# A change to a kernel

A Trainium2 kernel in raw Bass. Each change is traced through the code before it is run; then its result is given, and at the end why.

## The inputs

From the reference program:

~~~python
D_MODEL = 1024
BATCH = 1
SEQ = 512
DEPTH = 1
CHUNK = 64
GROUP_W = 512
N_GROUPS = 3
D_MIX = N_GROUPS * GROUP_W
H_A = 4
DH_A = GROUP_W // H_A
CONV_K = 4
POOL_WINDOWS = (2, 4, 8, 16)
N_POOL = len(POOL_WINDOWS)
DC_B = GROUP_W // N_POOL
H_C = 4
DH_C = GROUP_W // H_C
N_MEM = 256
EPS = 1e-6
_SIZES = (2 * GROUP_W, GROUP_W, GROUP_W, GROUP_W, 2 * H_A, GROUP_W, GROUP_W, GROUP_W, GROUP_W)
N_IN = sum(_SIZES)
_OFFS = tuple(int(v) for v in np.cumsum(_SIZES)[:-1])
SG_CHUNK = 128
SG_WIDTH = D_MODEL
SG_GROUPS = 8
SG_GROUP_DIM = SG_WIDTH // SG_GROUPS
GLA_HEADS = 4
GLA_KEY_DIM = D_MODEL // 2
GLA_VAL_DIM = D_MODEL
GLA_HEAD_K = GLA_KEY_DIM // GLA_HEADS
GLA_HEAD_V = GLA_VAL_DIM // GLA_HEADS
GLA_GATE_RANK = 16
GLA_GATE_TEMP = 16.0
GLA_CHUNK = 64
D_FF = 4 * D_MODEL
LN_EPS = 1e-5
DEEPNORM_ALPHA = (2.0 * DEPTH) ** 0.25
DEEPNORM_BETA = (8.0 * DEPTH) ** -0.25
D_IN = sum(SPLITS)
SPLIT_POINTS = [int(s) for s in np.cumsum(SPLITS)[:-1]]
def setup_inputs(seed=0):
    out = dict(first_inputs(seed))
    for name, value in second_inputs(seed + 1).items():
        if name != "x":
            out[name + "_2"] = value
    return out
def setup_inputs(seed=0):
    import zlib
    import numpy as np
    out = dict(_drawn_inputs(seed))
    spreads = {}
    factors = {'conv_b': 8.0,
     'mem_norm_g': 8.0,
     'b_in_2': 6.169,
     'sg_ln_g_2': 53.465,
     'sg_ln_b_2': 200.0,
     'sg_b_s_2': 6.223,
     'gla_w_gate2_2': 3.219,
     'gla_b_gate_2': 7.963,
     'gla_norm_g_2': 6.806,
     'ln1_b_2': 2.818,
     'ln2_b_2': 2.738,
     'pool_scale': 2.736,
     'mlstm_norm_g': 2.744}
    for name, (base, spread) in spreads.items():
        noise = np.random.default_rng([zlib.crc32(name.encode()), seed]).standard_normal(out[name].shape)
        drawn = base * np.exp(spread * noise) if base else spread * noise
        out[name] = __import__('jax').numpy.asarray(drawn.astype(out[name].dtype))
    for name, factor in factors.items():
        out[name] = (out[name] * factor).astype(out[name].dtype)
    return out
~~~

## The kernel

This version passes the check below. Parts that the changes do not touch are left out, as marked.

~~~python
import numpy as np
P = 128
S = 512
D = 1024
TT = S // P
KC = D // P
NMEM = 256
MT = NMEM // P
H = 4
GW = 512
RMS_EPS = 1e-6
LN_EPS = 1e-5
SCALE = float(P) ** -0.5
ALPHA = 2.0 ** 0.25
TEMP = 16
THIN = 16
STACK = 6 * THIN
LEVELS = 7
# ... lines 19 to 25 stand in the diff
PRODUCTS = 7 * QUADS
M1, M5, M6, M4, M3, M7, M2 = range(7)
VO = (M1, M2, M5, M3, M6, M7, M4)
VO_BANK = {M1: 2, M2: 2, M5: 4, M3: 4, M6: 6, M7: 6, M4: 2}
VO_FIRST = {M1: M2, M5: M3, M6: M7}
VO_LOADS, VO_ADDS = (2, 4, 0, 0), (6, 2, 0, 0)
VO_LEFT = (M5, M3, M6, M7)
VO_HALVES = (M5, M6, M4)
V1, V5, V6, V4, V3, V7, V2_ = (7 + m for m in (M1, M5, M6, M4, M3, M7, M2))
M_BANK = {M1: 2, M5: 4, M6: 6, M4: 0, M3: 4, M7: 6, M2: 2}
LN2_ORDER = (2, 3, 0, 1)
PAIRS = 8
P1, P5, P6, P2, P7, P3, P4 = range(7)
FF1_PRODUCTS = 7 * (PAIRS - 1)
FF1_SLOTS = 5
def block_list(a):
    w_in, w_kv, w_out = a["w_in"][0], a["w_mem_kv"][0], a["w_out"][0]
    w_in2, w_out2, w_ff1 = a["w_in_2"][0], a["w_out_2"][0], a["w_ff1_2"][0]
    def chunks(w):
        return w.rearrange("(k p) n -> p k n", p=P)
    blocks = []
    def fm(name, w, c0, width):
        for c in range(c0, c0 + width, 256):
            blocks.append(("fm", name, chunks(w)[:, :, c:c + 256]))
    def tm(name, w, c0, width, groups):
        for c in range(c0, c0 + width, 512):
            for g in groups:
                blocks.append(("tm", name, chunks(w)[:, 4 * g:4 * g + 4, c:c + 512]))
    fm("km", w_kv, 0, GW)
    tm("vm", w_kv, GW, GW, (0, 1))
# ... lines 56 to 75 left out
    return blocks
def two_blocks(nc, a, out, x1_spill, m_spill):
# ... lines 78 to 85 left out
    blocks = block_list(a)
    steps = {}
    for n, (_, name, _) in enumerate(blocks):
        steps.setdefault(name, []).append(n)
    first = {name: of[0] for name, of in steps.items()}
    def name_of(n):
        return blocks[n][1], steps[blocks[n][1]].index(n)
    base = 16512
    top = [base]
    def at(name, shape, offset, dt=f32):
        return nc.alloc_sbuf_tensor_at(name, shape, dt, offset=offset)
# ... lines 97 to 101 left out
    RAW = [place(f"w_raw{i}", [P, 2048]) for i in range(2)]
    WH = [place(f"w_hi{i}", [P, 2048], f32r) for i in range(2)]
    WL = [place(f"w_lo{i}", [P, 2048], f32r) for i in range(2)]
# ... lines 105 to 109 left out
    A = top[0]
# ... lines 111 to 142 left out
    WH.append(at("w_hi2", [P, 2048], A + 40 * K1, f32r))
    WL.append(at("w_lo2", [P, 2048], A + 48 * K1, f32r))
# ... lines 145 to 159 left out
    LF2 = at("log_f2", [P, TT, S], XS)
    EE = at("decay", [P, H * S], XS)
    KDTH = at("k_dec_t_hi", [P, H, TT, P], XS, f32r)
    KDTL = at("k_dec_t_lo", [P, H, TT, P], XS + 16 * K1, f32r)
    QE = at("q_decayed", [P, H * S], XS + 8 * K1)
    QEC = at("q_decayed_right_halves", [P, H * S // 2], XS + 8 * K1)
    KE = at("k_decayed", [P, H * S], XS + 16 * K1)
    SC = at("gla_scores", [P, H * TT, P], XS + 24 * K1)
    SCL = at("gla_scores_lo", [P, H, TT, P], XS + 24 * K1, f32r)
    RES = at("residual", [P, TT, D], A)
    XN = at("x_normed", [P, TT, D], A + 16 * K1)
    Y = at("y", [P, 12, S], A + 16 * K1)
    QK = at("qk", [P, 8, S], A + 40 * K1)
    V = at("v_and_ones", [P, TT, H, P + 1], A + 56 * K1)
    O = at("o_gate", [P, TT, GW], A + 64 * K1 + 64)
    KM = at("k_mem", [P, H, NMEM], A + 72 * K1 + 64)
    VM = at("v_mem", [P, MT, GW], A + 76 * K1 + 64)
# ... lines 177 to 182 stand in the diff
                                  ("lo", (XS + 4 * K1, XS + 12 * K1, XS + 12 * K1, A + 84 * K1))))
    FG = at("final_g_all", [P, D], A + 80 * K1 + 64)
    WG2 = at("w_gate2_repeated", [STACK, S], A + 84 * K1 + 64)
    PROB = [at(f"probs{i}", [P, H, NMEM], A + 56 * K1 + 4 * K1 * i) for i in range(2)]
    UP = at("u_padded", [P, 4, PAD + S], A + 40 * K1)
    PW = [at(f"pool_sum{i}", [P, PAD + S], A + 49 * K1 + 2560 * i) for i in range(2)]
    POOLW = at("pool_w_sb", [P, 4, P], A + 64 * K1)
    SINK = at("squares_sink", [P, D], A + 68 * K1)
    U = at("u_gelu", [P, KC, S], A)
    WSR = at("w_s_by_source", [P, 8, P], A)
    Q2 = at("q2", [P, H * S], A + 16 * K1)
    K2 = at("k2", [P, H * S], A + 24 * K1)
    CUM = at("cum", [P, H * S], A + 32 * K1)
    V2 = at("v2", [P, TT, D], A + 40 * K1)
    V2H = at("v2_hi", [P, TT, D], A + 16 * K1, f32r)
    V2L = at("v2_lo", [P, TT, D], A + 40 * K1, f32r)
    SCH = at("gla_scores_hi", [P, H, TT, P], A + 32 * K1, f32r)
# ... lines 200 to 204 left out
    BS = at("b_s_all", [P, 8, P], A + 76 * K1)
# ... lines 206 to 228 left out
    MH = [WH[0], at("w_hi3", [P, 2048], XS, f32r), WH[1]]
    ML_ = [WL[0], at("w_lo3", [P, 2048], XS + 8 * K1, f32r), WL[1]]
    MRAW = [at("w_raw2", [P, 2048], TURNED), RAW[0], RAW[1], at("w_raw3", [P, 2048], TURNED + 8 * K1)]
# ... lines 232 to 234 left out
    MH += [at(f"w_hi{i}", [P, 2048], A + o * K1, f32r) for i, o in ((4, 16), (5, 48))]
    ML_ += [at(f"w_lo{i}", [P, 2048], A + o * K1, f32r) for i, o in ((4, 32), (5, 64))]
# ... lines 237 to 244 left out
    with ctx:
        bank = [ctx.enter_context(nc.psum_tensor(f"bank{b}", [P, 512], f32)) for b in range(8)]
        def sem(name):
            return ctx.enter_context(nc.semaphore(name))
        w_loaded = [sem(f"w_loaded{i}") for i in range(2)]
        w_hi, w_lo, w_used = sem("w_hi_done"), sem("w_lo_done"), sem("w_block_used")
        w0_loaded, w1_loaded = [sem(f"w_block0_quarter{i}_loaded") for i in range(2)], sem("w_block1_first_half_loaded")
        w_half_hi = sem("w_block1_to_4_first_half_hi")
        w0_hi, w0_lo = sem("w_block0_first_quarter_and_second_half_hi"), sem("w_block0_to_4_early_parts_lo")
        own_lo = sem("w_lo_done_by_gpsimd")
        quad_raw = [sem(f"w_quadrants{s}_loaded") for s in range(QUADS)]
        quad_sum = [sem(f"w_quadrants{s}_summed") for s in range(QUADS)]
        hidden_diff, hidden_sums = sem("hidden_differences"), sem("hidden_sums")
        up_raw = [[sem(f"w_ff1_quadrant{k}{n}_loaded") for n in range(2)] for k in range(2)]
        w2_loaded, w2_hi, w2_lo = sem("w_ff1_block1_loaded"), sem("w_ff1_block1_hi"), sem("w_ff1_block1_lo")
        up_sum, up_hi, up_lo = sem("w_ff1_sums"), sem("w_ff1_hi"), sem("w_ff1_lo")
        h1_hi, h1_lo, left_sum, left_hi_done, left_lo_done = (sem(s) for s in ("h1_t_hi", "h1_t_lo", "h1_sums", "h1_sums_hi", "h1_sums_lo"))
        ff1_product, part_copied, parts_added, last_relu = (sem("ff1_" + s) for s in
                                                            ("product_done", "part_copied", "parts_added", "last_quadrant_relu"))
        ff1_relu = sem("ff1_relu")
        x_hi, x_lo = sem("x_hi_done"), sem("x_lo_done")
        bank_full = [sem(f"bank_full{b}") for b in range(8)]
        bank_free = [sem(f"bank_free{b}") for b in range(8)]
        ident_in, columns_in, tables_in, thin_in, fg_wg2_in = (
            sem(s + "_in") for s in ("ident", "columns", "tables_and_masks", "thin", "fg_and_wg2"))
        thin_hi, thin_lo = sem("thin_hi"), sem("thin_lo")
# ... lines 271 to 278 stand in the diff
        memt_in, mem_lo = [sem(f"mem_t_in{i}") for i in range(3)], sem("mem_t_lo")
        mem_diagonals, vm_scaled, ws_masked = (sem(s) for s in ("mem_diagonals", "vm_scaled", "w_s_masked"))
        x_normed, t_hi = (sem(s) for s in ("x_normed", "turned_hi"))
        softplus_done, logf_done, g_done, m_done, floor_done = (sem(s) for s in
                                                                ("softplus_done", "logf_done", "g_done", "m_done", "floor_done"))
        conv_first, qk_done = sem("conv_first_tap"), sem("qk_done")
        ml_arg, ml_exp, ml_ss, ml_h = sem("mlstm_arg"), sem("mlstm_exp"), sem("mlstm_ss"), sem("mlstm_h_done")
        max_done, probs_done = sem("softmax_max"), sem("probs_normed")
        pooled, yb_done, x1_done = sem("pooled"), sem("yb_done"), sem("x1_done")
        lg_min, lg_softplus = sem("logit_min"), sem("logit_softplus")
        lv_arg, lv_exp, lv_qk = sem("level_arg"), sem("level_exp"), sem("level_operands")
        av_gelu, v_centered, vhat_done, ga_sig, gb_sig = (sem(s) for s in
                                                          ("av_gelu", "v_centered", "vhat_done", "ga_sigmoid", "gb_sigmoid"))
        qc_exp, qcum_done, kd_arg, kd_exp, kd_done, etot_done = (sem("gla_" + s) for s in
                                                                ("qcum_exp", "qcum", "kdec_arg", "kdec_exp", "kdec", "exp_total"))
        kdt_hi, chunk_hi, chunk_lo = sem("gla_kdec_t_hi"), sem("gla_chunk_hi"), sem("gla_chunk_lo")
        m_ready = sem("m_ready")
        vo_hi, vo_lo = (sem("w_vo_" + s) for s in ("hi", "lo"))
# ... lines 297 to 299 left out
        centered = sem("ln_centered")
        ln_var, h1_done, h2_done, f1_done = sem("ln_var"), sem("h1_done"), sem("h2_done"), sem("f1_done")
        pool_chain, dve_chain, act_chain = sem("pool_chain"), sem("dve_chain"), sem("act_chain")
        block = ctx.enter_context(nc.Block())
        turn, uses, block_done = {}, [0] * 8, {}
        def full(eng, key):
            b, u = turn[key]
            eng.wait_ge(bank_full[b], u + 1)
            return bank[b]
        def free(ins, key):
            ins.then_inc(bank_free[turn[key][0]], 1)
        def drained(eng, key):
            b, u = turn[key]
            eng.wait_ge(bank_free[b], u + 1)
        def quarters(t):
            return t.rearrange("p (a b) -> p a b", a=4)
        def slot_of(n):
            return 2 if n - 1 in PAIRED else n % 2
# ... lines 318 to 323 stand in the diff
        HI_0, LO_0 = len(blocks), len(blocks) - 1
        assert ff1_0 % 2 == 0
        WO, WO2 = first["w_out"], first["w_out2"]
        WO_GROUPS = (0, 2, 1)
        GATES = first["q"]
        TURN_X = {3: (0, 1, 2, 3), 4: (4, 5, 6, 7)}
        ML = first["z_a"]
        AT = ML + 4
        Q = first["q2"]
        LOW = Q
        LV = first["a_v"]
        GO = LV + 2 * LEVELS
        SG = first["a_u"] + 4
        OWN = {WO + 5: 2, WO2 + 3: 3}
        PAIRED = tuple(OWN)
        MID = (3, ML, GO - 1, GO + 2)
        VO_AFTER = {GATES: (M1,), GATES + 1: (M2, M5), GATES + 2: (M3, M6), GATES + 3: (M7, M4),
# ... lines 341 to 344 left out
        def four_chunks(t):
            return t[:, :].rearrange("p (k c) -> p k c", k=4)
# ... lines 347 to 379 left out
        def vo_slot(i):
# ... lines 381 to 383 left out
            return WH[s], WL[s]
# ... lines 385 to 399 left out
        def up_raw_tile(k, n):
            return RAW[n][:, 1024 * k:1024 * (k + 1)].rearrange("p (c f) -> p c f", c=4)
# ... lines 402 to 420 left out
        def _(pe):
# ... lines 422 to 434 left out
            def fm_block(n, xh, xl, between=None, chunk_ready=None):
                wh, wlo = weights(n, (WH, WL))
                pe.wait_ge(w_lo, n + 1)
# ... lines 438 to 450 left out
            def vo_product(i, between=None):
                wh, wl = (four_chunks(t) for t in vo_slot(i))
# ... lines 453 to 483 left out
            def fm_block_by_halves(n, name, done, turns):
                wh, wlo = weights(n, (WH, WL))
# ... lines 486 to 506 left out
            def tm_block(n, g, groups, lhs, tiles=TT, between=None):
                wh, wlo = weights(n, (WH, WL))
                by_halves = blocks[n][1] == "vm"
                if not by_halves:
                    pe.wait_ge(w_lo, n + 1)
                for j in range(tiles):
# ... lines 513 to 515 left out
                    for kk in range(4):
                        if by_halves and j == 0 and kk == 0: pe.wait_ge(w0_lo, n + 2)
                        if by_halves and j == 0 and kk == 2: pe.wait_ge(w_lo, n + 1)
# ... lines 519 to 534 left out
            def tm_pair(n, groups, e, own, turn_one=None, turns=None):
                w = [weights(n - 1 + b, (WH, WL)) for b in range(2)]
                x = [staged(0), staged(own)]
                n0 = n + 1 - groups
                for b, j in ((0, 0), (0, 1), (1, 0), (1, 1), (0, 2), (1, 2), (0, 3), (1, 3)):
                    g, key = groups - 2 + b, ("tm", n0, j)
                    if j == 0:
                        pe.wait_ge(w_lo, n + b)
# ... lines 543 to 569 left out
            def warm_up():
                pe.wait_ge(ones_set, 1)
                for _ in range(WARM_UP):
# ... lines 573 to 579 left out
            def km_part(n, k0, k1):
                wh, wlo = weights(n, (WH, WL))
                if n == 0: pe.wait_ge(*{0: (w0_lo, 1), 2: (w_lo, 1), 4: (w0_lo, 3)}[k0])
                if n == 1: pe.wait_ge(*{0: (w0_lo, 2), 4: (w_lo, 2)}[k0])
# ... lines 584 to 637 left out
            def mlstm_scores(h):
                pe.wait_ge(qk_done, 8)
                for i, b, c0 in ((0, 2, 0), (1, 3, 0), (3, 3, 384), (2, 4, 0)):
# ... lines 641 to 643 left out
                    last = pe.matmul(bank[b][:, c0:c0 + S - i * P], QK[:, 4 + h, tile_of(i)], QK[:, h, i * P:S],
# ... lines 645 to 692 left out
            def pool_mix():
                pe.wait_ge(poolw_in, 16)
# ... lines 695 to 760 left out
            def sg_mix(i):
# ... lines 762 to 764 left out
                for g in (2 * i, 2 * i + 1):
                    dst = take(2 + g % 2, ("sg", g))
                    for j in range(TT):
                        last = pe.matmul(dst[:, tile_of(j)], VH[:, j, tile_of(g)], WST[:, g, :], start=True, stop=True)
                    give(last, ("sg", g))
# ... lines 770 to 792 left out
            for n in range(ff1_0):
# ... lines 794 to 811 left out
                elif name == "vm":
# ... lines 813 to 817 left out
                elif blocks[n][0] == "tm":
# ... lines 819 to 836 left out
            def ff1_pair_by_halves(turns):
                pair = weights(ff1_0, (WH, WL)), tuple(t[:, :].rearrange("p (k c) -> p k c", k=KC) for t in (W2H, W2L))
# ... lines 839 to 890 left out
            def product_tile(p, t):
                i, s = divmod(p, QUADS)
                key, slot = ("ff2", i, t), split_slot(p)
                wh, wl = four_chunks(MH[slot]), four_chunks(ML_[slot])
# ... lines 895 to 907 left out
            def product_ready(p):
                pe.wait_ge(w_lo, LO_0 + p + 1)
# ... lines 910 to 914 left out
                if p % QUADS < QUADS - 1:
                    n_used[0] += 1
                    last.then_inc(w_used, 1)
                    product_done[p] = (w_used, n_used[0])
                else:
                    b, u = turn["ff2", p // QUADS, 1]
                    product_done[p] = (bank_full[b], u + 1)
            for t in range(2):
                for p in (PRODUCTS - 2, PRODUCTS - 1):
                    product_ready(p)
                    product_tile(p, t)
        @block.scalar
        def _(act):
            links = [0]
            def link(ins):
                links[0] += 1
                ins.then_inc(act_chain, 1)
# ... lines 932 to 945 stand in the diff
                act.wait_ge(*slot_before["vo", i])
                c0 = 1024 if i % 7 in VO_HALVES else 0
                if c0:
                    act.activation(vo_slot(i)[0][:, 0:c0], raw[:, 0:c0], ACT.Copy).then_inc(vo_hi, 1)
                act.activation(vo_slot(i)[0][:, c0:], raw[:, c0:], ACT.Copy).then_inc(vo_hi, 1)
            def split_next(kind, which):
                if kind == "vo":
                    vo_split(which)
                else:
                    split(which)
            def vo_left_hi_of(i):
                u, m = divmod(i, 7)
                act.wait_ge(*vo_done[7 * u + {M5: M1, M3: M5, M6: M1, M7: M6}[m]])
                act.wait_ge(vo_sum, 4 * u + {M5: 1, M3: 3, M6: 2, M7: 4}[m])
                act.activation(vo_left_slot(i)[0][:, :, :], vo_sum_of(i), ACT.Copy).then_inc(vo_left_hi, 1)
            def silus(n):
                name, i = name_of(n)
                c0 = 4 if name == "k" else 0
                for t in range(2):
                    drained(act, ("fm", n, t))
                    c = c0 + 2 * i + t
                    act.activation(QK[:, c, :], QK[:, c, :], ACT.Silu).then_inc(qk_done, 1)
            def vo_first_copies():
                act.wait_ge(vo_first, 2)
                for t in range(2):
                    b = bank[VO_BANK[M1] + t]
                    act.activation(V[:, 2 + t, :, 0:P], quarters(b[:, :]), ACT.Copy).then_inc(vo_copied, 1)
                    act.activation(O[:, t, :], b[:, :], ACT.Copy, scale=-1.0).then_inc(vo_copied, 1)
                    act.activation(O[:, 2 + t, :], b[:, :], ACT.Copy, scale=-1.0).then_inc(vo_copied, 1)
            def v_first_rows():
                for t in range(2):
                    b = full(act, vo_key(M2, t))
                    free(act.activation(V[:, t, :, 0:P], quarters(b[:, :]), ACT.Copy), vo_key(M2, t))
# ... lines 979 to 994 left out
            def split_x(slot, src):
                act.activation(XH[slot][:, :], src, ACT.Copy).then_inc(x_hi, 1)
# ... lines 997 to 1008 left out
            def mem_values_scaled():
                for j in range(MT):
                    drained(act, ("tm", first["vm"], j))
                    act.wait_ge(rstd_done, TT + j + 1)
                    act.activation(VM[:, j, :], VM[:, j, :], ACT.Copy, scale=RST[:, j:j + 1]).then_inc(vm_scaled, 1)
# ... lines 1014 to 1027 left out
            def probs_copy(j):
                for i in range(2):
                    b = full(act, ("pT", j, i))
                    free(act.activation(PT[j % 2][:, 4 * i:4 * i + 4, :], quarters(b[:, :]), ACT.Copy), ("pT", j, i))
# ... lines 1032 to 1045 left out
            def chunk_split(j):
                act.activation(V2H[:, j, :], V2[:, j, :], ACT.Copy).then_inc(chunk_hi, 1)
                act.activation(SCH[:, :, j, :], SC[:, j::TT, :], ACT.Copy).then_inc(chunk_hi, 1)
# ... lines 1049 to 1055 left out
            def rows_hi(name, j):
                for i in range(2):
                    b = full(act, (name, j, i))
                    act.activation(TH[:, 4 * i:4 * i + 4, tile_of(j)], quarters(b[:, :]), ACT.Copy).then_inc(t_hi, 1)
            def x_chunks_hi(n):
                for c in TURN_X[n]:
                    b = full(act, ("xT", c))
                    act.activation(TH[:, c, :], b[:, :], ACT.Copy, scale=col(C_NORM + c)).then_inc(t_hi, 1)
            def side(n):
# ... lines 1065 to 1068 left out
                if n in (2, first["u"]):
# ... lines 1070 to 1072 left out
                    act.activation(w, THIN_RAW[:, :, :].unsqueeze(2).to_broadcast(w.shape), ACT.Copy).then_inc(thin_hi, 1)
                if n == 3: x_chunks_hi(3)
                if n == LOW:
                    act.wait_ge(fg_wg2_in, 16 * (1 + STACK // THIN))
                    act.activation(WG2S[:, :], WG2[:, :], ACT.Copy).then_inc(gate2_hi, 1)
# ... lines 1078 to 1080 left out
                    link(act.activation(q, q, ACT.Copy, scale=SCALE))
# ... lines 1082 to 1119 left out
                if n == GO - 1:
# ... lines 1121 to 1123 left out
                    for h in range(H):
                        b = full(act, ("kdT", h))
                        act.activation(KDTH[:, h, :, :], quarters(b[:, :]), ACT.Copy).then_inc(kdt_hi, 1)
# ... lines 1127 to 1130 left out
            def up_hi_of(g):
# ... lines 1132 to 1141 left out
                act.activation(UPH[g % FF1_SLOTS][:, :, :], up_place(i), ACT.Copy).then_inc(up_hi, 1)
            def drain(n):
                name, i = name_of(n)
                fm = [(("fm", n, t), 2 * i + t) for t in range(2)]
                if name == "km":
                    for key, c in fm:
                        b = full(act, key)
                        free(act.activation(KM[:, c, :], b[:, 0:NMEM], ACT.Copy), key)
                if name == "vm" and i == 1:
                    for j in range(MT):
                        b = full(act, ("tm", n - 1, j))
                        free(act.activation(VM[:, j, :], b[:, :], ACT.Copy), ("tm", n - 1, j))
                if name in ("q", "k"):
                    c0 = 4 if name == "k" else 0
                    for key, c in fm:
                        b = full(act, key)
                        act.activation(QK[:, c0 + c, :], b[:, :], ACT.Identity, bias=col(C_CB + c0 + c),
                                       scale=col(C_CW + 24 + c0 + c)).then_inc(conv_first, 1)
                to = {"qc": lambda c: QC[:, c, :], "u": lambda c: UP[:, c, PAD:PAD + S], "z_a": lambda c: Y[:, c, :],
                      "z_b": lambda c: Y[:, 4 + c, :], "z_c": lambda c: Y[:, 8 + c, :]}.get(name)
                if to:
                    if n == ML:
                        act.wait_ge(vo_left_lo, len(VO_LEFT))
                    for key, c in fm:
                        b = full(act, key)
                        free(act.activation(to(c), b[:, :], ACT.Silu if name[0] == "z" else ACT.Copy), key)
# ... lines 1168 to 1192 left out
                if name in ("a_u", "g_a", "r", "g_b"):
                    for key, c in fm:
# ... lines 1195 to 1199 left out
                        if name == "r":
                            if c == 0:
                                full(act, ("sg", 7))
# ... lines 1203 to 1205 left out
                if n == WO2:
                    act.wait_ge(w2_loaded, 16)
                    act.wait_ge(m_ready, KC)
                    act.activation(W2H[:, :], W2[:, :], ACT.Copy).then_inc(w2_hi, 1)
                if name == "w_out2" and i == 3:
                    for j in range(TT):
                        if j == TT - 1:
                            up_hi_of(0)
                        for half in range(2):
                            key, c = ("h1T", j, half), slice(4 * half, 4 * half + 4)
                            b = full(act, key)
                            act.activation(TH[:, c, tile_of(j)], quarters(b[:, :]), ACT.Copy).then_inc(h1_hi, 1)
                            if j < TT - 1:
                                free(act.activation(H1T[:, c, tile_of(j)], quarters(b[:, :]), ACT.Copy), key)
                    for half in range(2):
                        key, c = ("h1T", TT - 1, half), slice(4 * half, 4 * half + 4)
                        act.wait_ge(h1_lo, 2 * TT - 1 + half)
                        free(act.activation(H1T[:, c, tile_of(TT - 1)], quarters(bank[6 + half][:, :]), ACT.Copy), key)
# ... lines 1224 to 1244 left out
            def mem_chunks_hi(c0, c1, s):
                act.wait_ge(memt_in[s], 16)
                for c in range(c0, c1):
                    act.activation(MEMH[:, c, :], MEMT[:, c, :], ACT.Copy, scale=col(C_MEMN + c)).then_inc(t_hi, 1)
            act.wait_ge(w0_loaded[0], 16)
            act.activation(WH[0][:, 0:512], RAW[0][:, 0:512], ACT.Copy).then_inc(w0_hi, 1)
# ... lines 1251 to 1253 left out
            act.activation(WH[0][:, 512:1024], RAW[0][:, 512:1024], ACT.Copy).then_inc(w_hi, 1)
            mem_chunks_hi(2, 4, 1)
            act.wait_ge(w1_loaded, 16)
            act.activation(WH[1][:, 0:1024], RAW[1][:, 0:1024], ACT.Copy).then_inc(w_half_hi, 1)
            act.wait_ge(w_loaded[0], 16)
            act.activation(WH[0][:, 1024:], RAW[0][:, 1024:], ACT.Copy).then_inc(w0_hi, 1)
# ... lines 1260 to 1277 left out
            def left_sum_hi(dst, src, need):
                act.wait_ge(left_sum, need)
                act.activation(dst, src, ACT.Copy).then_inc(left_hi_done, 1)
# ... lines 1281 to 1286 left out
            def right_hi(p):
# ... lines 1288 to 1296 left out
                act.activation(MH[split_slot(p)][:, :], MRAW[s][:, :], ACT.Copy).then_inc(w_hi, 1)
            def left_hi(p):
# ... lines 1299 to 1308 left out
                act.activation(MXH[split_slot(p)], left_of(i, s), ACT.Copy).then_inc(x_hi, 1)
            def part_copy(q, i):
                act.wait_ge(ff1_product, 7 * (q - 1) + i + 1)
                if q > 1 and i == P1: act.wait_ge(parts_added, 3 * (q - 1))
                act.activation({P1: C1, P5: C5, P6: CU}[i][:, :], ff1_bank(q, i)[:, :], ACT.Copy).then_inc(part_copied, 1)
# ... lines 1314 to 1363 left out
            square_sum(PAIRS - 1, 2)
            for p in range(2, PRODUCTS):
                left_hi(p)
                right_hi(p)
        @block.vector
        def _(dve):
            links = [0]
            def link(ins):
                links[0] += 1
                ins.then_inc(dve_chain, 1)
                dve.wait_ge(dve_chain, links[0])
            def lower(dst, src, hi):
                return dve.tensor_tensor(dst, src, hi.bitcast(f32), ALU.subtract)
            def split(n, more=0):
                if n - 1 in PAIRED:
                    return
                w = blocks[n][2].shape[1] * blocks[n][2].shape[2]
# ... lines 1381 to 1394 stand in the diff
                c0 = 1024 if i % 7 in VO_HALVES else 0
                if c0:
                    dve.wait_ge(vo_hi, vo_count(i) - 1)
                    lower(lo[:, 0:c0], raw[:, 0:c0], hi[:, 0:c0]).then_inc(vo_lo, 1)
                dve.wait_ge(vo_hi, vo_count(i))
                lower(lo[:, c0:], raw[:, c0:], hi[:, c0:]).then_inc(vo_lo, 1)
            def split_next(kind, which):
                if kind == "vo":
                    vo_split(which)
                else:
                    split(which)
            def vo_sums(i):
                u, i = divmod(i, 7)
                a11, a12, a21, a22 = (XR[u][m][:, 4 * k:4 * k + 4, :] for m in range(2) for k in range(2))
                if i == M5:
                    dve.wait_ge(xr_done, 2 * u + 1)
                    dve.tensor_tensor(a21, a21, a22, ALU.subtract).then_inc(vo_sum, 1)
# ... lines 1412 to 1432 left out
            def vo_left_lo_of(i):
                dve.wait_ge(vo_left_hi, vo_left_count(i))
                hi, lo = vo_left_slot(i)
                lower(lo[:, :, :], vo_sum_of(i), hi[:, :, :]).then_inc(vo_left_lo, 1)
# ... lines 1437 to 1458 left out
            def v2_first_rows():
                dve.wait_ge(bv_in, 16)
# ... lines 1461 to 1499 left out
            def split_x(slot, e, src, more=0):
                dve.wait_ge(x_hi, more + (e + 1))
                lower(XL[slot][:, :], src, XH[slot][:, :]).then_inc(x_lo, 1)
# ... lines 1503 to 1542 left out
            def mlstm_weights(h):
# ... lines 1544 to 1555 left out
                for i, b, c0 in ((0, 2, 0), (1, 3, 0), (3, 3, 384), (2, 4, 0)):
# ... lines 1557 to 1559 left out
                    ins = dve.scalar_tensor_tensor(p[:, c], bank[b][:, c0:c0 + w], SCALE, p[:, c], ALU.mult, ALU.mult)
# ... lines 1561 to 1696 left out
            def chunk_split(j):
                dve.wait_ge(chunk_hi, 2 * j + 1)
                lower(V2L[:, j, :], V2[:, j, :], V2H[:, j, :]).then_inc(chunk_lo, 1)
                dve.wait_ge(chunk_hi, 2 * j + 2)
                lower(SCL[:, :, j, :], SC[:, j::TT, :], SCH[:, :, j, :]).then_inc(chunk_lo, 1)
            def k_dec_lower():
                full(dve, ("kdT", H - 1))
                for h in range(H):
                    dve.wait_ge(kdt_hi, h + 1)
                    b = full(dve, ("kdT", h))
                    free(lower(KDTL[:, h, :, :], quarters(b[:, :]), KDTH[:, h, :, :]), ("kdT", h))
# ... lines 1708 to 1727 left out
            def gla_y(j, i):
                b = full(dve, ("oT", j, i))
                if GO + 1 + j > first["g_b"]:
# ... lines 1731 to 1738 left out
            def add_branches(c0, c1):
                drained(dve, ("oT", TT - 1, 0))
                drained(dve, ("oT", TT - 1, 1))
                for c in range(c0, c1):
# ... lines 1743 to 1748 left out
            def v_norm(j):
                dve.wait_ge(av_gelu, TT + j + 1)
                half_stats(VH, j, 0)
                link(half_stats(VH, j, 1))
                mean_var(j).then_inc(ln_var, 1)
                dve.wait_ge(sg_in, 32)
                dve.wait_ge(ln_var, j + 1)
                dve.scalar_tensor_tensor(VH[:, j, :], VH[:, j, :], MV[:, j, 0:1], SGG[:, :], ALU.subtract,
                                         ALU.mult).then_inc(v_centered, 1)
                dve.wait_ge(v_centered, j + 1)
                dve.wait_ge(rstd_done, MT + TT + H + TT + j + 1)
                dve.scalar_tensor_tensor(VH[:, j, :], VH[:, j, :], RST[:, j:j + 1], SGB[:, :], ALU.mult,
                                         ALU.add).then_inc(vhat_done, 1)
            def w_s_lower():
                for t in range(2):
                    drained(dve, vo_key(V2_, t))
                dve.wait_ge(ws_in, 16)
                dve.tensor_tensor(WST[:, :, :], WSR[:, :, :], TRIU[:, :].unsqueeze(1).to_broadcast([P, 8, P]),
# ... lines 1767 to 1773 stand in the diff
                    link(dve.tensor_tensor(quarters(b[:, :]), quarters(b[:, :]),
                                           BS[:, g, :].unsqueeze(1).to_broadcast([P, TT, P]), ALU.add))
                    free(dve.tensor_tensor(U[:, g, :], U[:, g, :], b[:, :], ALU.mult), ("sg", g))
            def x_chunks_lo(n):
                for c in TURN_X[n]:
                    dve.wait_ge(t_hi, KC + c + 1)
                    free(dve.scalar_tensor_tensor(TL[:, c, :], bank[4 + c % 4][:, :], col(C_NORM + c),
                                                  TH[:, c, :].bitcast(f32), ALU.mult, ALU.subtract), ("xT", c))
            def side(n):
                if n in (1, 2):
                    for j in (2 * n - 2, 2 * n - 1):
                        dve.wait_ge(rstd_done, j + 1)
                        dve.tensor_scalar(XN[:, j, :], RES[:, j, :], RST[:, MT + j:MT + j + 1], None, ALU.mult).then_inc(x_normed, 1)
                if n in (2, first["u"]):
                    i = 0 if n == 2 else 1
                    dve.wait_ge(thin_hi, i + 1)
                    w = THIN_W[i][:, :, :, THIN:]
                    lower(w, THIN_RAW[:, :, :].unsqueeze(2).to_broadcast(w.shape), THIN_W[i][:, :, :, 0:THIN]).then_inc(thin_lo, 1)
# ... lines 1792 to 1797 left out
                if n == LOW:
                    r = slice(4 * THIN, 6 * THIN)
                    dve.wait_ge(gate2_hi, 1)
                    lower(WG2S[r, :], WG2[r, :], WG2S[r, :]).then_inc(gate2_lo, 1)
# ... lines 1802 to 1831 left out
                if n == first["u"] + 1: pool_window(0); pool_window(1)
                if n == first["u"] + 2: pool_window(2); pool_window(3)
# ... lines 1834 to 1853 left out
                if 0 <= n - first["a_u"] < TT: v_norm(n - first["a_u"])
# ... lines 1855 to 1874 left out
            def rows_lo(name, j, t0):
                for i in range(2):
                    dve.wait_ge(t_hi, t0 + 2 * j + i + 1)
                    free(lower(TL[:, 4 * i:4 * i + 4, tile_of(j)], quarters(bank[6 + i][:, :]),
                               TH[:, 4 * i:4 * i + 4, tile_of(j)]), (name, j, i))
            def h1_rows_lo(j):
                for half in range(2):
# ... lines 1882 to 1888 left out
                    lower(TL[:, c, tile_of(j)], src, TH[:, c, tile_of(j)]).then_inc(h1_lo, 1)
# ... lines 1890 to 1919 left out
            def up_lo_of(g):
                dve.wait_ge(up_hi, g + 1)
                lower(UPL[g % FF1_SLOTS][:, :, :], up_place(g % 7), UPH[g % FF1_SLOTS][:, :, :]).then_inc(up_lo, 1)
            def drain(n):
# ... lines 1924 to 1950 left out
                if name == "a_v" and i % 2:
                    h = slice(i // 2 * 512, i // 2 * 512 + 512)
                    dve.wait_ge(bv_in, 32)
# ... lines 1954 to 1957 left out
                if name == "g_a":
                    for key, c in fm:
                        dve.wait_ge(ga_sig, c + 1)
                        drained(dve, ("sg", c))
# ... lines 1962 to 1976 left out
                if n == WO2:
                    dve.wait_ge(w2_hi, 1)
                    lower(W2L[:, :], W2[:, :], W2H[:, :]).then_inc(w2_lo, 1)
# ... lines 1980 to 1986 left out
                if name == "w_out2" and i == 3:
                    dve.wait_ge(ln_in, 32)
# ... lines 1989 to 2012 left out
            def mem_chunks_lo(c0, c1):
                for c in range(c0, c1):
# ... lines 2015 to 2019 left out
            lower(WL[0][:, 0:512], RAW[0][:, 0:512], WH[0][:, 0:512]).then_inc(w0_lo, 1)
            mem_chunks_lo(0, 2)
            dve.wait_ge(w_hi, 1)
            lower(WL[0][:, 512:1024], RAW[0][:, 512:1024], WH[0][:, 512:1024]).then_inc(w_lo, 1)
            mem_chunks_lo(2, 4)
            dve.wait_ge(w_half_hi, 1)
            lower(WL[1][:, 0:1024], RAW[1][:, 0:1024], WH[1][:, 0:1024]).then_inc(w0_lo, 1)
            dve.wait_ge(w0_hi, 2)
            lower(WL[0][:, 1024:], RAW[0][:, 1024:], WH[0][:, 1024:]).then_inc(w0_lo, 1)
# ... lines 2029 to 2059 left out
            def left_sum_lo(dst, src, hi, n):
                dve.wait_ge(left_hi_done, n)
                lower(dst, src, hi).then_inc(left_lo_done, 1)
# ... lines 2063 to 2080 left out
            def right_lo(p):
                dve.wait_ge(w_hi, HI_0 + p + 1)
                lower(ML_[split_slot(p)][:, :], MRAW[p % QUADS][:, :], MH[split_slot(p)][:, :]).then_inc(w_lo, 1)
            def left_lo(p):
                dve.wait_ge(x_hi, E_FF2 + p + 1)
                lower(MXL[split_slot(p)], left_of(*divmod(p, QUADS)), MXH[split_slot(p)]).then_inc(x_lo, 1)
# ... lines 2087 to 2105 left out
            def last_norm(j, parts=1):
                r = LN2_ORDER.index(j)
                dve.wait_ge(ln_in, 64)
# ... lines 2109 to 2176 left out
        def _(pool):
# ... lines 2178 to 2188 left out
            def split_own(n):
                pool.wait_ge(w_hi, n + 1)
                pool.tensor_tensor(WL[2][:, :], RAW[n % 2][:, :], WH[2][:, :].bitcast(f32), ALU.subtract).then_inc(own_lo, 1)
            def load_all(dst, src, s):
                pool.dma_start(dst, src.partition_broadcast(P)).then_inc(s, 16)
# ... lines 2194 to 2199 left out
            def add_weights(i, k, n):
                u, s = i // 7, int(i % 7 == M3)
                pool.wait_ge(vo_lo, vo_count(i))
                pool.dma_start(four_chunks(VOR[2 * u + s]), vo_w[u][k, n], accum_op=ALU.add).then_inc(quad_sum[s], 16)
# ... lines 2204 to 2216 left out
            pool.dma_start(POOLW[:, :, :], a["pool_w"][0].rearrange("g c d -> c g d")).then_inc(poolw_in, 16)
            full(pool, ("yc", TT - 1))
            load_all(BV[:, :], a["b_in_2"][0, 3 * D:4 * D], bv_in)
            split_own(WO + 6)
            for j in range(TT):
                pool.wait_ge(squared, MT + TT + j + 1)
                rstd(RST[:, 6 + j:7 + j], SSQ[:, 6 + j:7 + j], 1, 1.0, RMS_EPS)
            pool.wait_ge(x1_done, TT)
            pool.dma_start(x1_spill.rearrange("(j p) n -> p j n", p=P), RES[:, :, :]).then_inc(x1_spilled, 16)
            for t in (SC[:, :, :], KE[:, :]):
                pool.memset(t, 0.0).then_inc(zeros_set, 1)
            add_weights(V1, 0, 1)
            add_weights(V5, 1, 1)
            add_weights(V3, 0, 1)
            add_weights(V6, 1, 0)
            pool.wait_ge(*vo_done[V3])
            load_all(BAV[:, :], a["b_in_2"][0, D:2 * D], bv_in)
            pool.wait_ge(vo_left_lo, vo_left_count(V7))
            pool.dma_start(WSR[:, :, :], a["w_s_by_source"]).then_inc(ws_in, 16)
            pool.wait_ge(*vo_done[V7])
            load_all(SGG[:, :], a["sg_ln_g_2"][0], sg_in)
# ... lines 2238 to 2244 stand in the diff
            for j in range(TT):
                pool.wait_ge(squared, MT + 2 * TT + H * (j + 1))
                rstd(RST[:, 10:14], SSQ[:, 10:14], 4, 1.0, LN_EPS)
            pool.wait_ge(m_ready, KC)
            pool.dma_start(RES[:, :, :], x1_spill.rearrange("(j p) n -> p j n", p=P)).then_inc(x1_back, 16)
            load_all(L1G[:, :], a["ln1_g_2"][0], ln_in)
            load_all(L1B[:, :], a["ln1_b_2"][0], ln_in)
            split_own(ff1_0)
            for j in range(TT):
                pool.wait_ge(ln_var, TT + j + 1)
                rstd(RST[:, j:j + 1], MV[:, j, 1:2], 1, 1.0, LN_EPS)
            def add_block(i, s, k, n):
                pool.wait_ge(w_lo, LO_0 + QUADS * i + s + 1)
                pool.dma_start(four_chunks(MRAW[s]), down[s, k, n], accum_op=ALU.add).then_inc(quad_sum[s], 16)
            add_block(M1, 0, 0, 1)
            for s in (2, 3):
                pool.wait_ge(quad_raw[s], 16)
# ... lines 2262 to 2266 left out
            load_all(L2G[:, :], a["ln2_g_2"][0], ln_in)
            load_all(L2B[:, :], a["ln2_b_2"][0], ln_in)
# ... lines 2269 to 2272 left out
        def _(sp):
            def load(n, src, more=0):
                if n >= 2:
                    sp.wait_ge(w_lo, more + (n - 1))
                k, c = blocks[n][2].shape[1:]
                sp.dma_start(RAW[n % 2][:, 0:k * c].rearrange("p (k c) -> p k c", c=c), src).then_inc(w_loaded[n % 2], 16)
            def load_part(n, k0, k1, s):
                c = slice(k0, k1)
                sp.dma_start(RAW[n][:, :].rearrange("p (k c) -> p k c", k=KC)[:, c, :], blocks[n][2][:, c, :]).then_inc(s, 16)
            def load_mem_t(k0, k1, s):
                c = slice(k0, k1)
                sp.dma_start(MEMT[:, c, :], a["mem_t"].rearrange("(k p) m -> p k m", p=P)[:, c, :]).then_inc(memt_in[s], 16)
            def load_x(j):
                sp.dma_start(RES[:, j, :], a["x"][0, j * P:j * P + P, :]).then_inc(x_in[j], 16)
            load_part(0, 0, 2, w0_loaded[0])
            load_mem_t(0, 2, 0)
            load_part(0, 2, 4, w0_loaded[1])
            load_mem_t(2, 4, 1)
            load_part(1, 0, 4, w1_loaded)
# ... lines 2292 to 2300 stand in the diff
            load_x(3)
            def thin_load(w, c):
                sp.dma_start(THIN_RAW[:, :, :], w[0].rearrange("(k p) n -> p k n", p=P)[:, :, c:c + THIN]).then_inc(thin_in, 16)
            thin_load(a["w_in"], 5 * GW)
            load(4, blocks[4][2])
            sp.dma_start(four_chunks(VOR[0]), vo_w[0][0, 0]).then_inc(quad_raw[0], 16)
            for j in range(MT):
                sp.dma_start(MEM[:, j, :], a["mem"][0, j * P:j * P + P, :]).then_inc(mem_in[j], 16)
            sp.dma_start(TRIU[:, :], a["c_triu"]).then_inc(tables_in, 16)
            sp.dma_start(PINV[:, :, :], a["c_pool_edge"].partition_broadcast(P)).then_inc(tables_in, 16)
            sp.dma_start(MASKF[:, :, :], a["c_masks"]).then_inc(tables_in, 16)
            load(GATES + 1, blocks[GATES + 1][2])
            sp.wait_ge(squared, TT + MT)
            sp.dma_start(four_chunks(VOR[1]), vo_w[0][1, 0]).then_inc(quad_raw[1], 16)
            load(GATES + 2, blocks[GATES + 2][2])
            sp.wait_ge(vo_lo, vo_count(M2))
            sp.dma_start(four_chunks(VOR[1]), vo_w[0][1, 1]).then_inc(quad_raw[1], 16)
            for n in range(GATES + 3, ff1_0):
# ... lines 2319 to 2328 left out
                load(n, blocks[n][2])
                if n == Q + 1:
                    sp.wait_ge(*block_done[WO + 5])
                    sp.dma_start(four_chunks(VOR[2]), vo_w[1][0, 0]).then_inc(quad_raw[0], 16)
                    sp.wait_ge(squared, MT + 2 * TT)
                    sp.dma_start(four_chunks(VOR[3]), vo_w[1][1, 0]).then_inc(quad_raw[1], 16)
                if n == Q + 3:
                    sp.wait_ge(vo_lo, vo_count(V2_))
                    sp.dma_start(four_chunks(VOR[3]), vo_w[1][1, 1]).then_inc(quad_raw[1], 16)
# ... lines 2338 to 2340 left out
            load(ff1_0, blocks[ff1_0][2])
            def load_up(q, k, n):
                sp.dma_start(up_raw_tile(k, n), up[q, k, n]).then_inc(up_raw[k][n], 16)
            for q in range(1, PAIRS):
                if q == 1:
                    sp.wait_ge(w_lo, LO_0)
# ... lines 2347 to 2360 left out
            def load_quad(s, k, n):
                sp.dma_start(four_chunks(MRAW[s]), down[s, k, n]).then_inc(quad_raw[s], 16)
# ... lines 2363 to 2367 left out
            for s in range(QUADS):
                sp.wait_ge(w_lo, LO_0 + QUADS * M4 + s + 1)
                load_quad(s, 1, 1)
            for s in range(QUADS):
                sp.wait_ge(w_lo, LO_0 + QUADS * M7 + s + 1)
# ... lines 2373 to 2418 left out
~~~

## The check

Each version is built for the chip and then run in the instruction-level simulator with its race detector on. The run must end, and the outputs must be finite and agree with the reference within bounds. A version can fail by a data race, a semaphore race, a deadlock, NaN or inf, wrong values, a read of memory that it has not written, or a refusal by the build. The simulator fills memory that was never written with NaN and refuses most reads of bytes that still belong to an earlier tile.

## Change 1, to the kernel above

~~~diff
--- before.py
+++ after.py
@@ -19,7 +19,7 @@
 WINDOWS = (2, 4, 8, 16)
 K1 = 1024
 DV = 256
-WARM_UP = 13
+WARM_UP = 18
 PAD = 8
 ML_OFF = (0, 512, 896, 1152)
 QUADS = 4
@@ -177,6 +177,7 @@
     XR = [[at(f"x_t_raw{u}{m}", [P, KC, 256], o + 8 * K1 * m) for m in range(2)] for u, o in enumerate((A + 16 * K1, A))]
     VOR = [at(f"w_vo_sums{i}", [P, 2048], o) for i, o in
            enumerate((A + 80 * K1 + 64, A + 32 * K1, A + 56 * K1, A + 64 * K1))]
+    VM_RAW = at("w_raw_vm0", [P, 2048], A + 64 * K1 + 64)
     VO0 = [at(f"w_vo_first_{s}", [P, 2048], XS + 8 * K1 * i, f32r) for i, s in enumerate(("hi", "lo"))]
     VOH, VOL = ([at(f"x_t_sum{i}_{s}", [P, 4, 256], o, f32r) for i, o in enumerate(places)]
                 for s, places in (("hi", (XS, XS + 8 * K1, A + 76 * K1, A + 80 * K1)),
@@ -271,8 +272,8 @@
         gate2_hi, gate2_lo, low_hi = sem("w_gate2_hi"), sem("w_gate2_lo"), sem("a_low_hi")
         mem_in, mb_in = [sem(f"mem_in{j}") for j in range(MT)], sem("m_all_in")
         x_in = [sem(f"x_in{j}") for j in range(TT)]
-        poolw_in, bv_in, ws_in, sg_in, bs_in, ln_in = (sem(s + "_in") for s in
-                                                        ("poolw", "bv", "ws", "sg", "bs", "ln"))
+        poolw_in, bv_in, ws_in, sg_in, vm0_loaded, ln_in = (sem(s + "_in") for s in
+                                                        ("poolw", "bv", "ws_and_bs", "sg", "w_vm0", "ln"))
         m_spilled, x1_spilled, x1_back, stored = (sem(s) for s in ("m_spilled", "x1_spilled", "x1_back", "stored"))
         ones_set, zeros_set, masks_set = (sem(s) for s in ("ones_set", "zeros_set", "masks_set"))
         squared, rstd_done = sem("squares_summed"), sem("rstd_done")
@@ -318,6 +319,8 @@
         def weights(n, pair):
             k, c = blocks[n][2].shape[1:]
             return tuple(t[slot_of(n)][:, 0:k * c].rearrange("p (k c) -> p k c", c=c) for t in pair)
+        def raw_of(n):
+            return VM_RAW if n == first["vm"] else RAW[n % 2]
         def tile_of(j):
             return slice(j * P, j * P + P)
         ff1_0 = first["ff1"]
@@ -932,14 +935,14 @@
                 act.wait_ge(act_chain, links[0])
             def split(n, loads=0, more=0):
                 w = blocks[n][2].shape[1] * blocks[n][2].shape[2]
-                act.wait_ge(w_loaded[n % 2], loads + 16 * (n // 2 + 1))
+                act.wait_ge(*((vm0_loaded, 16) if n == first["vm"] else (w_loaded[n % 2], loads + 16 * (n // 2 + 1 - (n % 2 == 0 and n > 2)))))
                 if n >= 2 and slot_of(n) != 2:
                     s, v = slot_before.get(n, block_done.get(n - 2))
                     act.wait_ge(s, more + v)
                 c0 = w // 2 if n in (1, 2, 3, GATES) else 0
                 if c0 and n != 1:
-                    act.activation(WH[n % 2][:, 0:c0], RAW[n % 2][:, 0:c0], ACT.Copy).then_inc(w_half_hi, 1)
-                act.activation(WH[slot_of(n)][:, c0:w], RAW[n % 2][:, c0:w], ACT.Copy).then_inc(w_hi, 1)
+                    act.activation(WH[n % 2][:, 0:c0], raw_of(n)[:, 0:c0], ACT.Copy).then_inc(w_half_hi, 1)
+                act.activation(WH[slot_of(n)][:, c0:w], raw_of(n)[:, c0:w], ACT.Copy).then_inc(w_hi, 1)
             def vo_split(i):
                 raw, loaded, count = vo_raw_of(i)
                 act.wait_ge(loaded, count)
@@ -1381,14 +1384,14 @@
                 c0 = w // 2 if n in (1, 2, 3, GATES) else 0
                 if c0 and n != 1:
                     dve.wait_ge(w_half_hi, n)
-                    ins = lower(WL[n % 2][:, 0:c0], RAW[n % 2][:, 0:c0], WH[n % 2][:, 0:c0])
+                    ins = lower(WL[n % 2][:, 0:c0], raw_of(n)[:, 0:c0], WH[n % 2][:, 0:c0])
                     ins.then_inc(w0_lo, 1)
                 dve.wait_ge(w_hi, more + (n + 1))
                 if n - 2 in PAIRED:
                     dve.wait_ge(own_lo, 1 + PAIRED.index(n - 2))
                     lower(WL[slot_of(n)][:, 0:w], RAW[n % 2][:, 0:w], WH[slot_of(n)][:, 0:w]).then_inc(w_lo, 2)
                     return
-                lower(WL[slot_of(n)][:, c0:w], RAW[n % 2][:, c0:w], WH[slot_of(n)][:, c0:w]).then_inc(w_lo, 1)
+                lower(WL[slot_of(n)][:, c0:w], raw_of(n)[:, c0:w], WH[slot_of(n)][:, c0:w]).then_inc(w_lo, 1)
             def vo_split(i):
                 hi, lo = vo_slot(i)
                 raw = vo_raw_of(i)[0]
@@ -1767,7 +1770,7 @@
                                   ALU.mult).then_inc(ws_masked, 1)
             def sg_gate(i):
                 if i == 0:
-                    dve.wait_ge(bs_in, 16)
+                    dve.wait_ge(ws_in, 32)
                 for g in (2 * i, 2 * i + 1):
                     drained(dve, fm_key("a_u", g))
                     b = full(dve, ("sg", g))
@@ -2238,7 +2241,7 @@
             load_all(SGB[:, :], a["sg_ln_b_2"][0], sg_in)
             for j in range(TT):
                 drained(pool, ("tm", first["a_v"] + 2, j))
-            load_all(BS[:, :, :], a["sg_b_s_2"][0], bs_in)
+            load_all(BS[:, :, :], a["sg_b_s_2"][0], ws_in)
             for j in range(TT):
                 pool.wait_ge(ln_var, j + 1)
                 rstd(RST[:, j:j + 1], MV[:, j, 1:2], 1, 1.0, LN_EPS)
@@ -2292,9 +2295,8 @@
             load_part(0, 4, 8, w_loaded[0])
             load_mem_t(4, 8, 2)
             load_part(1, 4, 8, w_loaded[1])
+            sp.dma_start(four_chunks(VM_RAW), blocks[2][2]).then_inc(vm0_loaded, 16)
             load_x(0)
-            sp.wait_ge(w0_lo, 3)
-            load(2, blocks[2][2])
             load_x(1)
             load(3, blocks[3][2])
             load_x(2)
~~~

### Trace

**1. The hunks in order.**
- `WARM_UP` goes from 13 to 18: loop count in `warm_up` on PE.
- New `VM_RAW`, [P, 2048] fp32 at `A + 64 * K1 + 64`.
- `bs_in` is replaced by `vm0_loaded`; `ws_in` gets the name "ws_and_bs".
- New `raw_of(n)`: `VM_RAW` for `first["vm"]`, else `RAW[n % 2]`.
- ACT `split`: the load wait and raw source change.
- DVE `split`: the raw source changes in two places.
- `sg_gate` waits `ws_in` 32.
- The `BS` DMA increments `ws_in`.
- SP loads block 2 into `VM_RAW` early; `wait_ge(w0_lo, 3)` and `load(2, ...)` go.

**2. Warm-up.** Five more PE instructions follow `pe.wait_ge(ones_set, 1)`. The loop body is left out. Only the trip count changes, and no printed semaphore count depends on it.

**3. Which block is `first["vm"]`?** `fm("km", w_kv, 0, GW)` steps c over 0 and 256: blocks 0 and 1. `tm("vm", ..., (0, 1))` gives blocks 2 and 3. So `first["vm"]` is 2, with shape [P, 4, 512]: 2048 columns, which `four_chunks(VM_RAW)` matches. SP's `blocks[2][2]` is the same block that `raw_of(2)` names. The early DMA fills all 2048 columns before either half is read.

**4. Load counts.** Is `w_loaded[0]` still consistent?
- Block 0's last part gives 16, matched by the direct wait for 16.
- Block 2 now waits `vm0_loaded` 16, met by its one DMA.
- Block 4 waits 16 * (2 + 1 - 1) = 32, and its load is the second increment: 16 + 16.
- Block 6 waits 48, its load being the third.
- Every later even block loses one load and one count. For odd n the subtraction is 0, so block 3 still waits 32: 16 from block 1's second part and 16 from `load(3)`.

No printed even wait is left one load short, so none can wait for ever.

**5. The removed SP waits.** `wait_ge(w0_lo, 3)` and the `w_lo >= 1` inside `load(2)` protected `RAW[0]` from being refilled while block 0 was read. The next refill is `load(4)`, which waits `w_lo >= 3`. The DVE sequence is: `WL[0]` 0:512, 512:1024 (`w_lo` 1), `WL[1]` 0:1024, `WL[0]` 1024: (`w0_lo` 3), block 1's rest (`w_lo` 2), block 2's rest (`w_lo` 3). The third increment follows all reads of block 0. ACT's reads precede them through `w0_hi` and `w_hi`.

**6. `load(3)` into `RAW[1]`.** It waits `w_lo >= 2`, but the lost wait also covered `w0_lo` 2, the reader of `RAW[1][:, 0:1024]`. Can that read still be running? The reader stands before the `w_lo` 2 instruction on DVE, with another DVE operation between. The Trainium skill's VectorE page states a pipeline flush after each operation, but warns that a flush is no visibility fence and that an operation not held may start earlier. What matters here is the earlier instruction's read, not visibility of its output. The queue is strict FIFO, and block 1's rest also waits for a fresh `w_hi`. The read is over by `w_lo` 2.

**7. Other instructions after the removed wait.** `load_x(0)` and `load_x(1)` write `RES[:, j, :]`; `load_x` has no wait in either version. They now start sooner, into bytes that no printed earlier instruction uses. SP reaches `load(3)` with only `w_lo` 2 outstanding, which of SP's loads needs blocks 0 and 1 and the `load_mem_t` parts, all already issued. No circular wait arises.

**8. Does `VM_RAW` share bytes with something live?** It spans A+65600 to A+73792.
- `V` has 4*4*129*4 = 8256 bytes from A+57344 and ends at A+65600, just adjacent.
- `KM` starts at A+73792, just adjacent.
- `O` is exactly the same range, first written in printed code by `vo_first_copies` after `vo_first` 2. That belongs to the products of the gate blocks. ACT read `VM_RAW` earlier on its own queue, and DVE's last read raises `w_lo` 3, which PE awaits before using the second half of block 2.
- `VOR[3]` is loaded after `n == Q + 1`, and `POOLW` late on Pool.

**9. `SINK`.** It spans A+69632 to A+73728, inside `VM_RAW`. Could an early square sum write it? The `mem` loads stand after `load(4)` on SP, which waits `w_lo >= 3`, so a mem square comes after the last DVE read of `VM_RAW`. The x squares could come sooner, but the instruction that increments `squared` for x, and its sink, are left out. `SINK` is declared beside `POOLW`, `UP` and `PW`, tensors of a later phase. This remains an open risk, not a finding. The places of `MEMT`, `MEM` and `MEMH` are also left out.

**10. Writers to the new operand.** `VM_RAW` is an SBUF fp32 tensor, written by a plain SP DMA and read by an ACT copy and a DVE subtract. Its start is a multiple of 4. The outputs stay `WH[0]` and `WL[0]`: `slot_of(2)` is 0 unless block 1 is in `PAIRED`, which holds WO+5 and WO2+3. The ACT wait on `slot_before`/`block_done` before refilling `WH[0]` is unchanged, and DVE follows through `w_half_hi` 2 and `w_hi` 3.

**11. Shared `ws_in`.** WSR adds 16 and BS adds 16. `w_s_lower` waits 16 and `sg_gate` waits 32. The 32 needs both DMAs complete. Can the 16 be met by a mixture? The Trainium skill's DMA page warns that two DMAs in flight on one semaphore can fill each other's count, and queue order is no help. Pool issues BS only after `vo_done[V7]`, the SGG and SGB issues, and `drained(pool, ("tm", first["a_v"] + 2, j))` for four tiles. None of these awaits `ws_in` directly.

The safe order comes if `w_s_lower` precedes the second a_v drain on DVE. `w_s_lower` needs only `V2_` drained, and it reads `WSR` at A. `U` lies at the same A and is filled from a_u, so the mask must be made before then. `drain` for a_v with `i % 2` is on DVE with the bias wait `bv_in` 32, so those bank releases appear to come from DVE. The call of `w_s_lower` and the freeing lines are left out. A call anywhere before the a_v+3 drain orders BS behind the passed wait; only a call between that drain and a_u would leave a mixture.

**12. Weighing.** The counts, shapes and refill guards close. The riskiest new access is SP's early write of `VM_RAW` over `O`/`SINK` bytes, closed for `O` by the late `vo_first` gate and for mem squares by `load(4)`'s `w_lo` 3. A data race through an early `SINK` write, or a semaphore race on `ws_in`, would need unseen placements. The printed lines favour a clean run.

Verdict before the run: it passes the check (chance of passing: 72 in 100).

### Result

The version passed the check. It also gave the right result on a Trainium2 chip.

## Why change 1 passed

A near version failed with a semaphore race:

~~~text
SemaphoreRace: Activation (I-6505) waits for semaphore $100 w_loaded0 >= 16, which can be met by SP (I-9800) (incremented it to 16) and also by SP (I-9803) (incremented it to 32): on hardware the wait may pass after either.
~~~

From that version to this one:

~~~diff
--- before.py
+++ after.py
@@ -273,6 +273,6 @@
         mem_in, mb_in = [sem(f"mem_in{j}") for j in range(MT)], sem("m_all_in")
         x_in = [sem(f"x_in{j}") for j in range(TT)]
-        poolw_in, bv_in, ws_in, sg_in, bs_in, ln_in = (sem(s + "_in") for s in
-                                                        ("poolw", "bv", "ws", "sg", "bs", "ln"))
+        poolw_in, bv_in, ws_in, sg_in, vm0_loaded, ln_in = (sem(s + "_in") for s in
+                                                        ("poolw", "bv", "ws_and_bs", "sg", "w_vm0", "ln"))
         m_spilled, x1_spilled, x1_back, stored = (sem(s) for s in ("m_spilled", "x1_spilled", "x1_back", "stored"))
         ones_set, zeros_set, masks_set = (sem(s) for s in ("ones_set", "zeros_set", "masks_set"))
@@ -936,5 +936,5 @@
             def split(n, loads=0, more=0):
                 w = blocks[n][2].shape[1] * blocks[n][2].shape[2]
-                act.wait_ge(w_loaded[n % 2], loads + 16 * (n // 2 + 1))
+                act.wait_ge(*((vm0_loaded, 16) if n == first["vm"] else (w_loaded[n % 2], loads + 16 * (n // 2 + 1 - (n % 2 == 0 and n > 2)))))
                 if n >= 2 and slot_of(n) != 2:
                     s, v = slot_before.get(n, block_done.get(n - 2))
@@ -1771,5 +1771,5 @@
             def sg_gate(i):
                 if i == 0:
-                    dve.wait_ge(bs_in, 16)
+                    dve.wait_ge(ws_in, 32)
                 for g in (2 * i, 2 * i + 1):
                     drained(dve, fm_key("a_u", g))
@@ -2242,5 +2242,5 @@
             for j in range(TT):
                 drained(pool, ("tm", first["a_v"] + 2, j))
-            load_all(BS[:, :, :], a["sg_b_s_2"][0], bs_in)
+            load_all(BS[:, :, :], a["sg_b_s_2"][0], ws_in)
             for j in range(TT):
                 pool.wait_ge(ln_var, j + 1)
@@ -2296,5 +2296,5 @@
             load_mem_t(4, 8, 2)
             load_part(1, 4, 8, w_loaded[1])
-            sp.dma_start(four_chunks(VM_RAW), blocks[2][2]).then_inc(w_loaded[0], 16)
+            sp.dma_start(four_chunks(VM_RAW), blocks[2][2]).then_inc(vm0_loaded, 16)
             load_x(0)
             load_x(1)
~~~

The easiest place to break is the count on `w_loaded[0]`. Block 2 is now loaded into `VM_RAW` with no wait in front, with only two other DMAs between it and block 0's last part, so both can be in flight together. The near version let both increment `w_loaded[0]`. Its message says the Activation wait for 16 can be met by either of two SP increments. The wait is the direct `act.wait_ge(w_loaded[0], 16)`, and the increments are those two loads: I-9800 and I-9803 are three apart, as the two DMAs are in the printed SP order. The Trainium skill's DMA page states the same rule: one semaphore per in-flight slot.

Here the load ends in `.then_inc(vm0_loaded, 16)`, and `split` waits `(vm0_loaded, 16)` for `first["vm"]`. The next increment of `w_loaded[0]` is `load(4)`, held by `sp.wait_ge(w_lo, more + (n - 1))` at 3. That follows DVE's last part of block 2, so block 0's wait has passed. The term `- (n % 2 == 0 and n > 2)` then gives block 4 its 32.

The merged `ws_in` has the same shape: WSR, then BS. Pool issues BS only after `drained(pool, ("tm", first["a_v"] + 2, j))`. Whether `w_s_lower` has passed its wait for 16 by then depends on lines left out; the clean run indicates that it has, or that BS's increment is ordered after WSR's.

The trace in hindsight. The forecast was right. Steps 4 and 5 decided it: 16, 32 and 48 for blocks 0, 4 and 6 recount correctly, and `load(4)` waits `w_lo` 3. Neither step says outright why block 0's wait for 16 cannot be met by a later increment, the near version's fault; the `w_lo` 3 of step 5 supplies that.

The ranges in step 8 recount: 65600 to 73792, equal to `O`. Step 7 is false in one detail: `load_x(0)` already stood before the removed wait, so only `load_x(1)` starts sooner, while `load_x(0)` now stands behind the new `VM_RAW` load. The verdict does not rest on it.

Step 9 left x squares into `SINK` open, and step 11 left the call of `w_s_lower` open; both rested on left-out lines. The clean run settles both for the simulator. The chip run gave the right result, which alone does not show the absence of a race.

To carry over. When a load is moved ahead of the wait that kept it behind an earlier load, check that the two no longer share a semaphore whose lower count someone waits for, unless the increment that the wait does not count is ordered after that wait or after the increments it counts, and recount every later wait on the semaphore it left.
